# A change to a kernel

A Trainium2 kernel in raw Bass. Each change is traced through the code before it is run; then its result is given, and at the end why.

## The inputs

From the reference program:

~~~python
D_MODEL = 1024
BATCH = 1
SEQ = 512
DEPTH = 1
D_MIX = D_MODEL
A_HEADS = 8
A_HEAD_DIM = 64
A_WIDTH = A_HEADS * A_HEAD_DIM
IDX_HEADS = 8
IDX_DIM = 32
TOPK_MAX = 256
B_HEADS = 8
B_NOPE_DIM = 64
B_ROPE_DIM = 32
B_V_DIM = 64
B_WIDTH = B_HEADS * B_V_DIM
Q_LORA = 256
KV_LORA = 128
ROPE_THETA = 10000.0
Q_BLOCK = 128
DEEPNORM_ALPHA = (2 * DEPTH) ** 0.25
DEEPNORM_BETA = (8 * DEPTH) ** -0.25
LN_EPS = 1e-5
RMS_EPS = 1e-6
IN_SPLITS = (A_WIDTH, A_WIDTH, A_WIDTH, A_WIDTH, IDX_HEADS * IDX_DIM, IDX_DIM, IDX_HEADS,
             Q_LORA, KV_LORA, B_ROPE_DIM, B_WIDTH)
D_IN = sum(IN_SPLITS)
kernel_name = "hymba_dsa_mla_deepnorm_layer"
_drawn_inputs = setup_inputs
def setup_inputs(seed: int = 0) -> dict:
    key = jax.random.key(seed)
    ks = jax.random.split(key, 10)
    x = jax.random.normal(ks[0], (BATCH, SEQ, D_MODEL), jnp.float32)
    positions = jnp.broadcast_to(jnp.arange(SEQ, dtype=jnp.int32), (BATCH, SEQ))
    col_scale = jnp.concatenate([
        jnp.ones((2 * A_WIDTH,), jnp.float32),
        jnp.full((A_WIDTH,), DEEPNORM_BETA, jnp.float32),
        jnp.ones((D_IN - 3 * A_WIDTH,), jnp.float32)])
    w_in = jax.random.normal(ks[1], (DEPTH, D_MODEL, D_IN), jnp.float32) * (D_MODEL ** -0.5) * col_scale
    q_norm_g = 1.0 + 0.01 * jax.random.normal(ks[2], (DEPTH, Q_LORA), jnp.float32)
    w_uq = jax.random.normal(ks[3], (DEPTH, Q_LORA, B_HEADS * (B_NOPE_DIM + B_ROPE_DIM)), jnp.float32) * (Q_LORA ** -0.5)
    kv_norm_g = 1.0 + 0.01 * jax.random.normal(ks[4], (DEPTH, KV_LORA), jnp.float32)
    ukv_scale = jnp.concatenate([jnp.ones((B_NOPE_DIM,), jnp.float32),
                                 jnp.full((B_V_DIM,), DEEPNORM_BETA, jnp.float32)])
    w_ukv = (jax.random.normal(ks[5], (DEPTH, KV_LORA, B_HEADS, B_NOPE_DIM + B_V_DIM), jnp.float32)
             * (KV_LORA ** -0.5) * ukv_scale).reshape(DEPTH, KV_LORA, B_HEADS * (B_NOPE_DIM + B_V_DIM))
    w_out = jax.random.normal(ks[6], (DEPTH, D_MIX, D_MODEL), jnp.float32) * (D_MIX ** -0.5) * DEEPNORM_BETA
    ln_g = 1.0 + 0.01 * jax.random.normal(ks[7], (DEPTH, D_MODEL), jnp.float32)
    ln_b = 0.01 * jax.random.normal(ks[8], (DEPTH, D_MODEL), jnp.float32)
    return {"x": x, "positions": positions, "w_in": w_in, "q_norm_g": q_norm_g,
            "w_uq": w_uq, "kv_norm_g": kv_norm_g, "w_ukv": w_ukv, "w_out": w_out,
            "ln_g": ln_g, "ln_b": ln_b}
def setup_inputs(seed=0):
    import zlib
    import numpy as np
    out = dict(_drawn_inputs(seed))
    spreads = {}
    factors = {'q_norm_g': 8.0, 'w_uq': 3.33, 'kv_norm_g': 8.0, 'ln_g': 5.73, 'ln_b': 5.982}
    for name, (base, spread) in spreads.items():
        noise = np.random.default_rng([zlib.crc32(name.encode()), seed]).standard_normal(out[name].shape)
        drawn = base * np.exp(spread * noise) if base else spread * noise
        out[name] = __import__('jax').numpy.asarray(drawn.astype(out[name].dtype))
    for name, factor in factors.items():
        out[name] = (out[name] * factor).astype(out[name].dtype)
    return out
~~~

## The kernel

This version passes the check below. Parts that the changes do not touch are left out, as marked.

~~~python
import numpy as np
import concourse.bass as bass
from concourse import mybir
from contextlib import ExitStack
P = 128
SEQ, D_MODEL = 512, 1024
TT = SEQ // P
KT = D_MODEL // P
A_HEADS, A_DIM = 8, 64
A_WIDTH = A_HEADS * A_DIM
IDX_HEADS, IDX_DIM = 8, 32
TOP_K = min(256, SEQ // 4)
B_HEADS, NOPE, ROPE_D, V_DIM = 8, 64, 32, 64
# ... lines 14 to 18 left out
BANK = 512
FREQ_A, FREQ_B = A_DIM // 2, ROPE_D // 2
NEG = -3.0e38
TAKEN = -3.3e38
def build(nc, x, xT, positions, pos_row, freqs, w_in, q_norm_g, w_uq, kv_norm_g, w_ukv, w_out, ln_g, ln_b, out):
# ... lines 24 to 30 left out
    G_IDX, G_LAT, G_Q, G_K, G_V, G_GA, G_GB = range(7)
# ... lines 32 to 42 left out
    LOADS = [None if q in SPLIT_LOADS else w_cols(*FRONT[2 * q], FRONT[2 * q][1] + 2) for q in range(KT)]
# ... lines 44 to 60 left out
    ACC_GROUP = {g: n for n, g in enumerate((G_IDX, G_Q, G_K, G_V, G_GA, G_GB))}
    ORDER = [3, 2, 1, 0]
    HEADS = A_HEADS
# ... lines 64 to 70 stand in the diff
    def unit(u):
        if u < NU_A:
            n, r = divmod(u, BLOCK_UNITS)
            v, h = BLOCKS[n][r % 2], r // 2
        else:
            v, h = divmod(u, HEADS)
        m = ORDER[v % TT]
        return v, m, h, (m + 1) * P
    def turned_at(u):
        return [w for w in (u - A_T_LAG, u - T_LAG) if 0 <= w < NU and (w < NU_A) == (w == u - A_T_LAG)]
# ... lines 81 to 85 left out
    def sum_col(u):
        v, m, h, N = unit(u)
        return HEADS * (A_RANK.index(v) if v < TT else v) + h
    O_AFTER = [[turned_at(TURN_AT[i])[-1], NU_A + HEADS * (i + 1) + OT_AT - T_LAG + 1 if i < TT - 1 else NU] for i in range(TT)]
    slots = []
    for u in range(NU + 1):
        if u < NU:
            slots.append(u)
        for i in range(TT):
            for b in range(2):
                if u == O_AFTER[i][b]:
                    slots.append((i, b))
    OUT_AT = [NU_A + HEADS * (i + 1) + OT_AT + 2 for i in range(TT)]
# ... lines 99 to 107 stand in the diff
    x_hi = sb("x_hi", 0, [P, KT, SEQ], f32r)
    x_lo = sb("x_lo", 16, [P, KT, SEQ], f32r)
    qbT = sb("qbT", 0, [B_QK, B_HEADS, SEQ])
    kaT_swap = sb("kaT_swap", 178, [P, A_HEADS, SEQ], f32r)
    w_hi = sb("w_hi", 32, [P, RING, BANK], f32r)
    w_lo = sb("w_lo", 48, [P, RING, BANK], f32r)
    wo_hi = sb("wo_hi", 32, [P, KT, 2, BANK], f32r)
    w_raw = sb("w_raw", 64, [P, RING, BANK])
    wo_lo_a = sb("wo_lo_a", 64, [P, RING, BANK], f32r)
    qpe_tok = sb("qpe_tok", 76, [P, TT, B_HEADS * ROPE_D])
# ... lines 118 to 122 left out
    ik_hi = sb("ik_hi", 86, [P, SEQ], f32r)
    ik_lo = sb("ik_lo", 88, [P, SEQ], f32r)
    latT_hi = sb("latT_hi", 80, [P, QL_T + 1, SEQ], f32r)
# ... lines 126 to 132 stand in the diff
    y_last = sb("y_last", 0, [P, D_MODEL])
    x_raw = sb("x_raw", 98, [P, KT, SEQ])
    ik_st = sb("ik_st", 110, [P, TT, 4, IDX_DIM])
    kaT = sb("kaT", 98, [P, A_HEADS, SEQ], f32r)
    wo_raw_b = sb("wo_raw_b", 98, [P, KT // 2, 2, BANK])
    wo_lo_b = sb("wo_lo_b", 98, [P, KT // 2, 2, BANK], f32r)
# ... lines 139 to 147 left out
    kbT = sb("kbT", 114, [B_QK, B_HEADS, SEQ])
    relu = sb("relu", 130, [P, 4, BANK])
    vb = sb("vb", 130, [P, TT, B_HEADS * V_DIM])
    idx_tok = sb("idx_tok", 138, [P, TT, N_IDX])
    lat_tok = sb("lat_tok", 143, [P, TT, N_LAT])
    gate = sb("gate", 138, [P, TT, D_MODEL])
    warm = sb("warm", 154, [P, P])
# ... lines 155 to 176 stand in the diff
        return wo_lo_a[:, (C_OUT + 2 * k + half) % RING] if k < KT // 2 else wo_lo_b[:, k - KT // 2, half]
    def y_of(i):
        return y_last if i == TT - 1 else y
# ... lines 180 to 193 left out
    with ExitStack() as ctx:
        ps = ctx.enter_context(nc.psum_tensor("ps", [P, 8, BANK], f32))
        acc, side = ps[:, 0:4], ps[:, 4:8]
        ps_o, ps_y, ps_s, ps_pT = ps[:, 0:2], ps[:, 2:4], ps[:, 4:6], ps[:, 6:8]
        def sem(name):
            return ctx.enter_context(nc.semaphore(name))
# ... lines 200 to 230 left out
        q_low_ready, k_low_ready = sem("q_low_ready"), sem("k_low_ready")
        q_hi_ready, k_hi_ready = sem("q_hi_ready"), sem("k_hi_ready")
        bias_ready = sem("bias_ready")
# ... lines 234 to 243 stand in the diff
        out_ps_ready, out_ps_read, y_ready = sem("out_ps_ready"), sem("out_ps_read"), sem("y_ready")
        var_ready, rstd_ready = sem("var_ready"), sem("rstd_ready")
        dve_step = sem("dve_step")
        block = ctx.enter_context(nc.Block())
        F_IQ = TT
        F_IK = F_IQ + 2
        F_LOGIT = F_IK + 1
        LOGITS = [(m, (h,)) for m in (2, 3) for h in range(IDX_HEADS)] + [(1, (h, h + 4)) for h in range(4)]
        LOGITS_USED = [sum(len(heads) for m, heads in LOGITS[:i + 1]) for i in range(len(LOGITS))]
        F_LAT = F_LOGIT + len(LOGITS)
# ... lines 254 to 265 left out
        def wait_chunk_used(eng, c):
            g, k = divmod(c, KT)
            if c < N_MIXED - 1:
                eng.wait_ge(chunk_used, c + 1)
            elif c == N_MIXED - 1:
                eng.wait_ge(acc_ready, TT)
            elif c < 2 * KT - 1:
                eng.wait_ge(chunk_used, c)
            elif c == 2 * KT - 1:
                eng.wait_ge(side_ready, TT)
            elif k < KT - 1:
                eng.wait_ge(chunk_used, (KT - 1) * g + k + 1)
            else:
                eng.wait_ge(acc_ready, TT * (ACC_GROUP[g] + 1))
        def wait_tok(eng, g, m):
            if g == G_LAT:
                eng.wait_ge(side_read[m], 2)
            else:
                eng.wait_ge(acc_read[m], 2 * (ACC_GROUP[g] + 1))
        def low_part(eng, src, dst, h):
            rows, low = slice(A_DIM * (h % 2), A_DIM * (h % 2 + 1)), slice(A_DIM * (1 - h % 2), A_DIM * (2 - h % 2))
            return eng.tensor_tensor(dst[low, h, :], src[rows, h // 2, :], dst[rows, h, :], ALU.subtract)
        def out_ps(i, b):
# ... lines 289 to 295 stand in the diff
                eng.wait_ge(probsT_copied_dve, n)
            else:
                eng.wait_ge(probsT_copied, u + 1 - n)
        def copy_free(eng, u):
            if u < NU_A:
                if last_user(u) is not None:
                    eng.wait_ge(pv_done, 4 * (last_user(u) // 4 + 1))
# ... lines 303 to 332 stand in the diff
            blocks = [(b, h) for h in halves for b in range(len(PIECES[i]))] if i == 0 else \
                     [(b, h) for b in range(len(PIECES[i])) for h in halves]
# ... lines 335 to 337 left out
        def _(sp):
            def load(q):
# ... lines 340 to 342 left out
                if q in SPLIT_LOADS:
                    for c in (2 * q, 2 * q + 1):
                        g, k = FRONT[c]
                        src, n = w_cols(g, k, k + 1)
                        if c > 0:
                            sp.dma_start(w_raw[:, c % RING:c % RING + 1, 0:n], src).then_inc(w_loaded[q % RPAIR], 16)
                else:
                    src, n = LOADS[q]
                    sp.dma_start(w_raw[:, s:s + 2, 0:n], src).then_inc(w_loaded[q % RPAIR], 16)
# ... lines 352 to 423 left out
        def _(pool):
# ... lines 425 to 464 left out
            for m in range(TT):
# ... lines 466 to 471 left out
                src, t1, t2 = (v.rearrange("p (h a f) -> p h a f", a=2, f=FREQ_B)
                               for v in (qpe_tok[:, m, :], tmp[:, 0, 0:n], tmp[:, 1, 0:n]))
                cos, sin = (trig[:, j, m, :].unsqueeze(1).broadcast_to([P, B_HEADS, FREQ_B]) for j in (1, 0))
                for a in range(2):
                    pool.tensor_tensor(t1[:, :, a], src[:, :, a], cos, ALU.mult).then_inc(q_step, 1)
                    pool.tensor_tensor(t2[:, :, a], src[:, :, 1 - a], sin, ALU.mult).then_inc(q_step, 1)
                pool.wait_ge(q_step, 2 * (A_HEADS // 2) + 4 * (m + 1))
                pool.tensor_tensor(src[:, :, 0], t1[:, :, 0], t2[:, :, 0], ALU.subtract).then_inc(qpe_rotated, 1)
                pool.tensor_tensor(src[:, :, 1], t1[:, :, 1], t2[:, :, 1], ALU.add).then_inc(qpe_rotated, 1)
            def scale_gate(i):
                m = ORDER[i]
                pool.wait_ge(rinv_ready, i + 1)
                wait_tok(pool, G_GB, m)
                g3 = gate[:, m, A_WIDTH:].rearrange("p (h d) -> p h d", h=HEADS)
                pool.tensor_tensor(g3, g3, rinv.unsqueeze(2).broadcast_to([P, HEADS, V_DIM]), ALU.mult).then_inc(gate_scaled, 1)
            for i, k in enumerate(WO_ORDER):
# ... lines 488 to 496 left out
                if k < KT // 2:
                    pool.wait_ge(wo_hi_ready, 2 * i + 2)
                    for h in range(2):
                        pool.tensor_tensor(wo_lo(k, h), raw[h], wo_hi[:, k, h], ALU.subtract).then_inc(w_lo_ready, 1)
            def scale_gate_a(v):
                m = ORDER[v]
                pool.wait_ge(rinv_a_ready, A_RANK.index(v) // 2 + 1)
                wait_tok(pool, G_GA, m)
# ... lines 505 to 514 stand in the diff
                for h in range(2):
                    pool.tensor_tensor(wo_lo(k, h), wo_raw_b[:, k - KT // 2, h], wo_hi[:, k, h],
# ... lines 517 to 549 stand in the diff
        def _(act):
            act.dma_start(w_raw[:, 0:1, 0:N_IDX], w_cols(G_IDX, 0, 1)[0]).then_inc(first_loaded, 16)
# ... lines 552 to 555 left out
            def split_hi(c):
# ... lines 557 to 561 left out
                dst = w_hi[:, s, 0:n]
                if c >= RING:
                    wait_chunk_used(act, c - RING)
                act.activation(dst, w_raw[:, s, 0:n], ACT.Copy).then_inc(w_hi_ready, 1)
            def evac_group(g):
                dst = {G_IDX: idx_tok, G_LAT: lat_tok, G_Q: qT, G_K: kT, G_V: va}.get(g, gate)
# ... lines 568 to 573 left out
                if g == G_LAT:
                    for m in range(TT):
                        act.wait_ge(side_ready, m + 1)
                        act.activation(dst[:, m, 0:n], side[:, m, 0:n], ACT.Copy).then_inc(side_read[m], 2)
# ... lines 578 to 588 left out
            def idx_high(n):
                act.wait_ge(side_ready, n + 1)
                dst = iq_hi[:, n - F_IQ, :] if n < F_IK else ik_hi[:, :]
                act.activation(dst, side[:, n % 4, 0:SEQ - P if n < F_IK else SEQ], ACT.Copy).then_inc(idx_hi_ready, 1)
            def relu_unit(i):
                m, heads = LOGITS[i]
                n, N = F_LOGIT + i, len(heads) * (m + 1) * P
# ... lines 596 to 606 left out
            def high_parts(src, dst, i, done):
                for a in range(2):
                    rows = slice(A_DIM * a, A_DIM * (a + 1))
# ... lines 610 to 649 left out
            for m in range(TT):
                act.wait_ge(acc_ready, A_QPE + m + 1)
                act.activation(qpe_tok[:, m, :], acc[:, m, 0:B_HEADS * ROPE_D], ACT.Copy).then_inc(acc_read[m], 2)
            act.wait_ge(const_ready, 5)
            act.activation(unused, minus_half[:, 0:1], ACT.Exp)
            def exp_unit(u):
                N = unit(u)[3]
                act.wait_ge(masked_ready, u + 1)
                act.activation(probs[:, u % NPROBS, 0:N], probs[:, u % NPROBS, 0:N], ACT.Exp, bias=neg_max[:, u % 8:u % 8 + 1],
                               scale=-1.0, accum_out=row_sum[:, sum_col(u):sum_col(u) + 1]).then_inc(probs_ready, 1)
            for first, dst in ((A_QN, qbT), (A_KN, kbT)):
                for p in range(4):
                    act.wait_ge(acc_ready, first + p + 1)
                    act.activation(dst[0:NOPE, 2 * p, :], acc[0:NOPE, p], ACT.Copy).then_inc(acc_read[p], 1)
# ... lines 664 to 666 left out
            for m in range(TT):
                act.wait_ge(acc_ready, A_VB + m + 1)
                act.activation(vb[:, m, :], acc[:, m], ACT.Copy).then_inc(acc_read[m], 2)
            def copy_probsT(u):
                N = unit(u)[3]
                act.wait_ge(transposed, slot_of[u] + 1)
                dst = copy_free(act, u)
                act.activation(dst, ps_pT[:, slot_of[u] % 2, 0:N], ACT.Copy).then_inc(probsT_copied, 1)
            def copy_oT_hi(i, b):
                if i == 0 and b == 0:
                    act.wait_ge(wo_hi_ready, 2 * KT)
                if i >= 2 and b == 0:
# ... lines 679 to 710 stand in the diff
                        copy_probsT(w)
# ... lines 712 to 738 stand in the diff
            count = [0]
            def step(ins):
                ins.then_inc(dve_step, 1)
                count[0] += 1
                return count[0]
            def after(ins):
                dve.wait_ge(dve_step, step(ins))
            V = nc.vector
            def x_low(k):
                dve.wait_ge(x_loaded[k if k < 2 else 1 + k // 2], 16)
                dve.wait_ge(x_hi_ready if k > 0 else x0_hi_ready, max(k, 1))
                V.tensor_tensor(x_lo[:, k, :], x_raw[:, k, :], x_hi[:, k, :], ALU.subtract).then_inc(x_lo_ready, 1)
# ... lines 751 to 800 left out
            for m in range(TT):
                wait_tok(dve, G_LAT, m)
                for j, (a, b) in enumerate(((0, Q_LORA), (Q_LORA, Q_LORA + KV_LORA))):
                    src = lat_tok[:, m, a:b]
# ... lines 805 to 826 left out
            for i, (m, heads) in enumerate(LOGITS):
                N = (m + 1) * P
# ... lines 829 to 872 left out
            def qpe_blocks(m):
                dve.wait_ge(qpe_rotated, 2 * TT)
                V.transpose(qpe_blk[:, :, m, :], qpe_tok[:, m, :].rearrange("p (h d) -> p h d", d=ROPE_D)).then_inc(qpe_blocked, 1)
            def mask_unit(u):
                v, m, h, N = unit(u)
# ... lines 878 to 880 left out
                dve.wait_ge(scores_ready, u + 1)
                if u == 0:
                    dve.wait_ge(bias_ready, 1)
                if u >= NPROBS:
                    dve.wait_ge(transposed, slot_of[u - NPROBS] + 1)
                V.tensor_tensor_reduce(out=probs[:, u % NPROBS, 0:N], in0=ps_s[:, u % 2, 0:N], in1=bias, scale=-scale,
                                       scalar=3.0e38, op0=ALU.add, op1=ALU.min,
                                       accum_out=neg_max[:, u % 8:u % 8 + 1]).then_inc(masked_ready, 1)
            for first, dst in ((A_QN, qbT), (A_KN, kbT)):
                for p in range(4):
                    dve.wait_ge(acc_ready, first + p + 1)
                    V.tensor_copy(dst[0:NOPE, 2 * p + 1, :], acc[NOPE:P, p]).then_inc(acc_read[p], 1)
# ... lines 893 to 895 left out
            def copy_probsT(u):
                dve.wait_ge(transposed, slot_of[u] + 1)
                V.tensor_copy(copy_free(dve, u), ps_pT[:, slot_of[u] % 2, 0:unit(u)[3]]).then_inc(probsT_copied_dve, 1)
            def row_sums_a(n):
                dve.wait_ge(probs_ready, BLOCK_UNITS * (n + 1))
                if n > 0:
                    dve.wait_ge(gate_a_scaled, 2 * n)
                V.reciprocal(rinv_a, row_sum[:, BLOCK_UNITS * n:BLOCK_UNITS * (n + 1)]).then_inc(rinv_a_ready, 1)
            def gate_oaT(v):
                half = gate[:, ORDER[v], 0:A_WIDTH]
# ... lines 906 to 938 stand in the diff
                if b == 0:
                    dve.wait_ge(xres_loaded[i % 2], 16 * (i // 2 + 1))
# ... lines 941 to 943 left out
                V.scalar_tensor_tensor(out=v[:, cols], in0=x_res[:, i % 2, cols], scalar=ALPHA, in1=src,
                                       op0=ALU.mult, op1=ALU.add).then_inc(out_ps_read, 1)
                dve.wait_ge(out_ps_read, 2 * i + b + 1)
                n = BANK if i < TT - 1 else BANK // 2
                for a in range(cols.start // n, cols.stop // n):
                    step(V.bn_stats(stats[:, 6 * a:6 * a + 6], v[:, a * n:(a + 1) * n]))
            def ln_stats(i):
                dve.wait_ge(dve_step, count[0])
                after(V.bn_aggr(aggr[:, 0:2], stats[:, 0:12 if i < TT - 1 else 24]))
                V.tensor_scalar(aggr[:, 2:3], aggr[:, 1:2], LN_EPS, None, ALU.add).then_inc(var_ready, 1)
# ... lines 954 to 959 left out
            def ln_scale(i, b):
# ... lines 961 to 963 left out
                V.scalar_tensor_tensor(out=v[:, cols], in0=v[:, cols], scalar=rstd, in1=lnb[:, cols],
                                       op0=ALU.mult, op1=ALU.add).then_inc(y_ready, 1)
# ... lines 966 to 970 left out
            for u in range(NU):
                if u >= 2:
                    mask_unit(u)
# ... lines 974 to 984 stand in the diff
                    row_sums_a(u // BLOCK_UNITS - 1)
                if u - 1 in TURN_AT:
# ... lines 987 to 1018 stand in the diff
                pieces = range(len(PIECES[t]))
                for b in pieces:
# ... lines 1021 to 1027 left out
        def _(pe):
            mm = nc.tensor.matmul
            def products(dst, pairs, start, stop):
                for j, (a, b) in enumerate(pairs):
                    ins = mm(dst, a, b, start=start and j == 0, stop=stop and j == len(pairs) - 1)
# ... lines 1033 to 1035 left out
            def mixed_chunks():
                for step in range(N_MIXED + LO_LAG):
# ... lines 1038 to 1045 left out
                    if c >= 0:
# ... lines 1047 to 1050 left out
                        for m in range(TT):
                            t = slice(m * P, (m + 1) * P)
                            ins = products(front_bank(g, m), ((x_hi[:, k, t], w_lo[:, s, 0:n]), (x_lo[:, k, t], w_hi[:, s, 0:n])),
# ... lines 1054 to 1058 left out
            def latent_chunks():
                n = GROUPS[G_LAT][1]
                for c in range(N_MIXED, 2 * KT):
# ... lines 1062 to 1064 left out
                    for m in range(TT):
                        t = slice(m * P, (m + 1) * P)
                        wh, wl = w_hi[:, s, 0:n], w_lo[:, s, 0:n]
                        ins = products(front_bank(G_LAT, m), ((x_hi[:, k, t], wh), (x_hi[:, k, t], wl), (x_lo[:, k, t], wh)),
# ... lines 1069 to 1073 left out
            def group(g, beside=None):
                n = GROUPS[g][1]
                for k in range(KT):
# ... lines 1077 to 1080 left out
                    for m in range(TT):
# ... lines 1082 to 1090 left out
                        ins = products(acc[:, m, 0:n], pairs, k == 0, k == KT - 1)
# ... lines 1092 to 1129 left out
            def lat_transposes():
                pe.wait_ge(lat_normed, 2 * TT)
                for t in range(QL_T + 1):
                    bank = fill(F_LAT + t)
                    for m in range(TT):
                        ins = nc.tensor.transpose(bank[:, m * P:(m + 1) * P], lat_tok[:, m, t * P:(t + 1) * P], ident[:, :])
# ... lines 1136 to 1159 left out
            for m in range(TT):
                pe.wait_ge(acc_read[m], seen(A_QPE + m))
                t0 = slice(m * P, (m + 1) * P)
                for t in range(QL_T):
                    s = (C_UQP + t) % RING
                    ins = products(acc[:, m, 0:npe], ((latT_hi[:, t, t0], w_hi[:, s, 0:npe]), (latT_hi[:, t, t0], w_lo[:, s, 0:npe]),
                                                      (latT_lo[:, t, t0], w_hi[:, s, 0:npe])), t == 0, t == QL_T - 1)
                ins.then_inc(acc_ready, 1)
            for p in range(4):
                pe.wait_ge(acc_read[p], seen(A_QN + p))
                for t in range(QL_T):
                    s, cols = (C_UQN + t) % RING, slice(p * P, (p + 1) * P)
                    ins = products(acc[:, p], ((w_hi[:, s, cols], latT_hi[:, t, :]), (w_hi[:, s, cols], latT_lo[:, t, :]),
                                               (w_lo[:, s, cols], latT_hi[:, t, :])), t == 0, t == QL_T - 1)
                ins.then_inc(acc_ready, 1)
            def scores(u):
                v, m, h, N = unit(u)
# ... lines 1177 to 1182 left out
                if v < TT:
# ... lines 1184 to 1191 left out
                    ins = mm(ps_s[:, b, 0:N], qaT[:, h, t], kaT_swap[:, h, 0:N], start=False, stop=True)
                else:
# ... lines 1194 to 1198 left out
                    ins = mm(ps_s[:, b, 0:N], qbT[:, h, t], kbT[:, h, 0:N], start=True, stop=True)
                ins.then_inc(scores_ready, 1)
# ... lines 1201 to 1203 left out
            for p in range(4):
                pe.wait_ge(acc_read[p], seen(A_KN + p))
                s, cols = C_UKN % RING, slice(p * P, (p + 1) * P)
                products(acc[:, p], ((w_hi[:, s, cols], latT_hi[:, QL_T, :]), (w_hi[:, s, cols], latT_lo[:, QL_T, :]),
                                     (w_lo[:, s, cols], latT_hi[:, QL_T, :])), True, True).then_inc(acc_ready, 1)
            for m in range(TT):
                pe.wait_ge(acc_read[m], seen(A_VB + m))
                s, t0 = C_UKV % RING, slice(m * P, (m + 1) * P)
                products(acc[:, m], ((latT_hi[:, QL_T, t0], w_hi[:, s, :]), (latT_hi[:, QL_T, t0], w_lo[:, s, :]),
                                     (latT_lo[:, QL_T, t0], w_hi[:, s, :])), True, True).then_inc(acc_ready, 1)
            def slot(n):
                if n < 2:
# ... lines 1216 to 1226 stand in the diff
                bank = slot(slot_of[u])
                pe.wait_ge(probs_ready, u + 1)
                for j in range(m + 1):
                    ins = nc.tensor.transpose(bank[:, j * P:(j + 1) * P], probs[:, u % NPROBS, j * P:(j + 1) * P], ident[:, :])
                ins.then_inc(transposed, 1)
            def outputs(u):
                v, m, h, N = unit(u)
                if v < TT:
                    if u % 4 < 3:
                        return
                    if u % BLOCK_UNITS == 3:
                        for b in range(2):
                            bank = 2 * (u // BLOCK_UNITS) + b
                            pe.wait_ge(acc_read[bank], ACC_LAST[bank])
                        for t in range(TT):
                            wait_tok(pe, G_V, t)
                    for w in (u - 3, u - 2):
                        v, m, h, N = unit(w)
                        for a in range(2):
                            wait_copied(pe, w + 2 * a)
                        for j in range(m + 1):
                            for a in range(2):
                                ins = mm(oa_bank(v)[A_DIM * a:A_DIM * (a + 1), h // 2 * P:(h // 2 + 1) * P],
                                         va[:, j, (h + a) * A_DIM:(h + a + 1) * A_DIM],
                                         probsT[buffer_of(w + 2 * a)][:, j * P:(j + 1) * P], start=(j == 0), stop=(j == m))
# ... lines 1252 to 1272 stand in the diff
                if b == 0:
                    pe.wait_ge(gate_a_scaled, A_RANK.index(i) + 1)
                else:
                    pe.wait_ge(gate_scaled, i + 1)
                for j in range(4):
                    ins = nc.tensor.transpose(bank[:, j * P:(j + 1) * P], gate[:, m, (4 * b + j) * P:(4 * b + j + 1) * P], ident[:, :])
                ins.then_inc(transposed, 1)
            def out_products(i, a, z):
                last, steps = i == TT - 1, out_steps(i)
                for n in range(a, z):
                    b, k, j = steps[n]
                    first, final = n == steps.index((b, 0, 0)), n == steps.index((b, KT - 1, 2))
                    cols = PIECES[i][b]
                    half, wcols = cols.start // BANK, slice(cols.start % BANK, cols.start % BANK + cols.stop - cols.start)
                    if b == 0 and j in (0, 2) and k in (0, KT // 2):
                        pe.wait_ge((oT_hi_ready, None, oT_lo_ready)[j], 2 * i + 1 + (k > 0))
                    if i == 0 and n in (0, 3 * KT):
                        pe.wait_ge(w_lo_ready, C_OUT + (KT if n == 0 else 2 * KT))
                    if first:
                        if last:
# ... lines 1293 to 1299 stand in the diff
                            pe.wait_ge(out_ps_read, 2 * i - 1 + b)
                    o, w = ((0, wo_hi[:, k, half]), (0, wo_lo(k, half)), (1, wo_hi[:, k, half]))[j]
                    ins = mm(out_ps(i, b), oT[i % 2][:, o, k, :], w[:, wcols], start=first, stop=final)
                    if final:
                        ins.then_inc(out_ps_ready, 1)
            oT = (oT0, oT1)
            NSTEP = 6 * KT
            per = NSTEP // HEADS
            for u in range(NU + PV_LAG):
# ... lines 1309 to 1322 left out
                if 0 <= u - A_HALF_AT < 8:
                    out_products(0, 3 * (u - A_HALF_AT), 3 * (u - A_HALF_AT + 1))
                if 0 <= u - OUT_AT[0] - 2 < 6:
                    out_products(0, 3 * KT + 4 * (u - OUT_AT[0] - 2), 3 * KT + 4 * (u - OUT_AT[0] - 1))
                for t in range(1, TT - 1):
                    if 0 <= u - OUT_AT[t] < HEADS:
                        out_products(t, per * (u - OUT_AT[t]), per * (u - OUT_AT[t] + 1))
            done = per * (NU + PV_LAG - OUT_AT[TT - 2])
            out_products(TT - 2, done, NSTEP - LAST_STEPS)
# ... lines 1332 to 1355 stand in the diff
    from concourse.bass_utils import run_bass_kernel_spmd
    nc = bacc.Bacc("TRN2", target_bir_lowering=False, num_devices=1)
    a = {n: np.asarray(v) for n, v in inputs.items()}
    uq = a["w_uq"][0].reshape(Q_LORA, B_HEADS, B_QK)
    ukv = a["w_ukv"][0].reshape(KV_LORA, B_HEADS, NOPE + V_DIM)
    def parts(w, n):
        return np.concatenate([w[:, :, :n].reshape(w.shape[0], -1), w[:, :, n:].reshape(w.shape[0], -1)], axis=1)
    freq_a, freq_b = ((np.float32(10000.0) ** (-np.arange(0, d, 2, dtype=np.float32) / np.float32(d))).astype(np.float32)
                      for d in (A_DIM, ROPE_D))
# ... lines 1365 to 1387 left out
~~~

## The check

Each version is built for the chip and then run in the instruction-level simulator with its race detector on. The run must end, and the outputs must be finite and agree with the reference within bounds. A version can fail by a data race, a semaphore race, a deadlock, NaN or inf, wrong values, a read of memory that it has not written, or a refusal by the build. The simulator fills memory that was never written with NaN and refuses most reads of bytes that still belong to an earlier tile.

## Change 1, to the kernel above

~~~diff
--- before.py
+++ after.py
@@ -64,7 +64,6 @@
     NU_A = TT * HEADS
     NU = 2 * NU_A
     NPASS = 2 * TT
-    NPAIR = TT * B_HEADS // 2
     BLOCKS = [(0, 3), (1, 2)]
     A_RANK = [v for block in BLOCKS for v in block]
     BLOCK_UNITS = 2 * HEADS
@@ -99,9 +98,6 @@
     PIECES = [[slice(0, BANK), slice(BANK, D_MODEL)]] * (TT - 1) + [[slice(0, BANK), slice(BANK, BANK + BANK // 2),
                                                                     slice(BANK + BANK // 2, D_MODEL)]]
     slot_of = {x: n for n, x in enumerate(slots)}
-    VB_ORDER = [3, 0, 1, 2]
-    PAIR_AT = {NU_A + 2 * g + 2 + PV_LAG: g for g in range(NPAIR) if NU_A + 2 * g + 2 + PV_LAG < NU}
-    PAIRS_LATE = NPAIR - len(PAIR_AT)
     base = -(-nc.sbuf_base // 64) * 64
     def sb(name, kib, shape, dt=f32):
         return nc.alloc_sbuf_tensor_at(name, shape, dt, offset=base + int(kib * 1024))
@@ -126,7 +122,6 @@
     latT_lo = sb("latT_lo", 86, [P, QL_T + 1, SEQ], f32r)
     oT0 = sb("oT0", 80, [P, 2, KT, P], f32r)
     wo_early = sb("wo_early", 80, [P, 2, 2, BANK])
-    obT = sb("obT", 92, [P, B_HEADS // 2, P])
     tmp = sb("tmp", 94, [P, 2, BANK])
     qpe_blk = sb("qpe_blk", 94, [P, B_HEADS, TT, ROPE_D])
     y = sb("y", 94, [P, D_MODEL])
@@ -155,22 +150,19 @@
     va = sb("va", 154, [P, TT, A_WIDTH])
     qaT = sb("qaT", 162, [P, A_HEADS, SEQ], f32r)
     oT1 = sb("oT1", 24, [P, 2, KT, P], f32r)
-    probsT_b = sb("probsT_b", 162, [P, 3, 2, BANK], f32r)
-    vb_parts = [sb(f"vb_parts{j}", kib, [P, B_HEADS // 2, 4, V_DIM], f32r) for j, kib in enumerate((174, 196, 130, 88))]
+    probsT_b = sb("probsT_b", 162, [P, 8, BANK])
     probs = sb("probs", 16, [P, NPROBS, BANK])
     trig_tmp = sb("trig_tmp", 178, [P, 2, TT * FREQ_B])
     rope_tmp = sb("rope_tmp", 114, [P, 2, TT, (IDX_HEADS + 1) * IDX_DIM])
     probsT = [sb(f"probsT{j}", kib, [P, BANK]) for j, kib in enumerate((24, 26, 28, 30, 92, 88, 90, 94, 96))]
     causal = sb("causal", 194, [P, SEQ])
     score = sb("score", 196, [P, (2 + 3 + 4) * P])
-    half_sum = sb("half_sum", 200, [P, 2, 2, P])
     trig = sb("trig", 200.5, [P, 2, TT, FREQ_B])
     ident = sb("ident", 202, [P, P])
     kpe_tok = sb("kpe_tok", 202.5, [P, TT, ROPE_D])
     small = sb("small", 203, [P, 256])
     pos_i = sb("pos_i", 204, [P, TT], i32)
     freq_sb = sb("freq_sb", 204.25, [P, 2 + FREQ_B])
-    crossed = sb("crossed", 204.5, [P, 2, P])
     kpe_blk = sb("kpe_blk", 204.5, [P, TT, ROPE_D])
     SQ = 32
     def wo_lo(k, half):
@@ -234,10 +226,8 @@
         scores_ready, masked_ready, probs_ready = sem("scores_ready"), sem("masked_ready"), sem("probs_ready")
         transposed, probsT_copied, probsT_copied_dve = sem("transposed"), sem("probsT_copied"), sem("probsT_copied_dve")
         pv_done = sem("pv_done")
-        probsT_lo_ready = sem("probsT_lo_ready")
-        vb_hi_ready, vb_lo_dve, vb_lo_pool = sem("vb_hi_ready"), sem("vb_lo_dve"), sem("vb_lo_pool")
-        pair_read, pair_crossed, pair_merged = sem("pair_read"), sem("pair_crossed"), sem("pair_merged")
-        rinv_ready, gate_scaled, obT_ready = sem("rinv_ready"), sem("gate_scaled"), sem("obT_ready")
+        rinv_ready, gate_scaled = sem("rinv_ready"), sem("gate_scaled")
+        gate_b_turned, ob_ps_read = sem("gate_b_turned"), sem("ob_ps_read")
         o_ps_read, gate_a_scaled, gate_a_turned = sem("o_ps_read"), sem("gate_a_scaled"), sem("gate_a_turned")
         rinv_a_ready = sem("rinv_a_ready")
         oT_hi_ready, oT_lo_ready = sem("oT_hi_ready"), sem("oT_lo_ready")
@@ -289,7 +279,7 @@
             bank = (ps_s[:, 0], ps_s[:, 1], ps_o[:, 0])[b] if i == TT - 1 else ps_y[:, b]
             return bank[:, 0:PIECES[i][b].stop - PIECES[i][b].start]
         def by_dve(u):
-            return u < NU_A and u % 4 != ACT_COPY
+            return u < NU_A and u % 2 == 0
         def wait_copied(eng, u):
             n = sum(by_dve(w) for w in range(u + 1))
             if by_dve(u):
@@ -303,30 +293,17 @@
                 elif buffer_of(u) >= 7:
                     eng.wait_ge(qpe_placed, 16 * P // SQ)
                 return probsT[buffer_of(u)][:, 0:unit(u)[3]]
-            if u >= NU_A + 3:
-                eng.wait_ge(pv_done, u - 2)
-            return probsT_b[:, u % 3, 0, 0:unit(u)[3]]
-        def oaT(i):
-            return gate[:, ORDER[i], 0:A_WIDTH].rearrange("p (a b) -> p a b", a=4)
+            if u >= NU_A + 8:
+                eng.wait_ge(pv_done, 4 * ((u - 8) // 4 + 1))
+            return probsT_b[:, u % 8, 0:unit(u)[3]]
+        def oT_src(i, b):
+            return gate[:, ORDER[i], A_WIDTH * b:A_WIDTH * (b + 1)].rearrange("p (a b) -> p a b", a=4)
         def oa_bank(v):
             return (ps_o, ps_y)[A_RANK.index(v) // 2][:, A_RANK.index(v) % 2]
-        def pair_done(g):
-            return NU_A + 2 * (g + 1)
-        def merge_pair(eng, g):
-            eng.wait_ge(pair_crossed, 2 * (g + 1))
-            if g % 4 == 0 and g > 0:
-                eng.wait_ge(oT_lo_ready, 2 * (g // 4))
-            for a in range(2):
-                rows = slice(V_DIM * a, V_DIM * (a + 1))
-                eng.tensor_tensor(obT[rows, g % 4], half_sum[rows, g % 2, a], crossed[rows, g % 2],
-                                  ALU.add).then_inc(pair_merged, 1)
-                if g >= POOL_PAIRS:
-                    eng.wait_ge(pair_merged, 2 * g + a + 1)
         def oT_low(eng, i, b):
             dst = (oT0, oT1)[i % 2]
             eng.wait_ge(oT_hi_ready, 2 * i + b + 1)
-            src = oaT(i) if b == 0 else obT[:, :, :]
-            eng.tensor_tensor(dst[:, 1, 4 * b:4 * b + 4, :], src, dst[:, 0, 4 * b:4 * b + 4, :],
+            eng.tensor_tensor(dst[:, 1, 4 * b:4 * b + 4, :], oT_src(i, b), dst[:, 0, 4 * b:4 * b + 4, :],
                               ALU.subtract).then_inc(oT_lo_ready, 1)
         def out_steps(i):
             halves = ((0, KT // 2), (KT // 2, KT))
@@ -505,10 +482,6 @@
                 g3 = gate[:, m, 0:A_WIDTH].rearrange("p (h d) -> p h d", h=HEADS)
                 r = rinv_a[:, HEADS * (A_RANK.index(v) % 2):HEADS * (A_RANK.index(v) % 2 + 1)]
                 pool.tensor_tensor(g3, g3, r.unsqueeze(2).broadcast_to([P, HEADS, A_DIM]), ALU.mult).then_inc(gate_a_scaled, 1)
-            def vb_low_pool(j):
-                pool.wait_ge(vb_hi_ready, VB_ORDER.index(j) + 1)
-                pool.tensor_tensor(vb_parts[j][:, :, 1:3], vb[:, j, :].rearrange("p (q a d) -> p q a d", a=2, d=V_DIM),
-                                   vb_parts[j][:, :, 0:4:3], ALU.subtract).then_inc(vb_lo_pool, 1)
             def wo_low_b(k):
                 pool.wait_ge(raw_b_loaded[k - KT // 2], 16)
                 pool.wait_ge(wo_hi_ready, 2 * WO_ORDER.index(k) + 2)
@@ -517,33 +490,21 @@
                                        ALU.subtract).then_inc(w_lo_ready, 1)
             for v in BLOCKS[0]:
                 scale_gate_a(v)
-            vb_low_pool(3)
-            oT_low(pool, 0, 0)
-            vb_low_pool(2)
             for v in BLOCKS[1]:
                 scale_gate_a(v)
-            for k in range(KT // 2, KT - 2):
+            oT_low(pool, 0, 0)
+            for k in range(KT // 2, KT):
                 wo_low_b(k)
             def root(i):
                 pool.wait_ge(var_ready, i + 1)
                 pool.tensor_tensor(rstd, aggr[:, 2:3], minus_half[:, 0:1], ALU.pow).then_inc(rstd_ready, 1)
-            for g in range(POOL_PAIRS, NPAIR):
-                if g > 0 and g % 4 == 0:
-                    oT_low(pool, g // 4 - 1, 1)
-                merge_pair(pool, g)
-                if g <= 2:
-                    wo_low_b(KT - 3 + g)
-                if g == 1:
-                    scale_gate(0)
-                if g == 5:
-                    scale_gate(1)
-                if g == 8:
+            for i in range(TT):
+                scale_gate(i)
+                if i < TT - 1:
+                    oT_low(pool, i, 1)
+                if i == 1:
                     root(0)
-                if g == 9:
-                    scale_gate(2)
-                if g == NPAIR - 3:
-                    scale_gate(3)
-                    root(1)
+            root(1)
             root(2)
             root(3)
         @block.scalar
@@ -679,32 +640,14 @@
                     act.wait_ge(out_ps_ready, 2 * (i - 1))
                 if b == 0:
                     act.wait_ge(o_ps_read, A_RANK.index(i) + 1)
-                    src = oaT(i)
                 else:
-                    act.wait_ge(obT_ready, i + 1)
-                    src = obT[:, :, :]
-                act.activation((oT0, oT1)[i % 2][:, 0, 4 * b:4 * b + 4, :], src, ACT.Copy).then_inc(oT_hi_ready, 1)
-            def turn_gate(v):
-                n = slot_of[v, 0]
+                    act.wait_ge(ob_ps_read, i + 1)
+                act.activation((oT0, oT1)[i % 2][:, 0, 4 * b:4 * b + 4, :], oT_src(i, b), ACT.Copy).then_inc(oT_hi_ready, 1)
+            def turn_gate(i, b):
+                n = slot_of[i, b]
                 act.wait_ge(transposed, n + 1)
-                act.activation(gate[:, ORDER[v], 0:A_WIDTH], ps_pT[:, n % 2], ACT.Copy).then_inc(gate_a_turned, 1)
-            def vb_high(n):
-                j = VB_ORDER[n]
-                if n == 0:
-                    act.wait_ge(pv_done, BLOCK_UNITS)
-                if n == 1:
-                    act.wait_ge(scores_ready, NU_A)
-                    act.wait_ge(masked_ready, NU_A)
-                if j == 2:
-                    act.wait_ge(vb_lo_dve, 2)
-                act.activation(vb_parts[j][:, :, 0:4:3], vb[:, j, :].rearrange("p (q a d) -> p q a d", a=2, d=V_DIM),
-                               ACT.Copy).then_inc(vb_hi_ready, 1)
-            def cross_pair(g):
-                act.wait_ge(pair_read, g + 1)
-                if g >= 2:
-                    act.wait_ge(pair_merged, 2 * (g - 1))
-                act.activation(crossed[0:V_DIM, g % 2], half_sum[V_DIM:P, g % 2, 0], ACT.Copy).then_inc(pair_crossed, 1)
-                act.activation(crossed[V_DIM:P, g % 2], half_sum[0:V_DIM, g % 2, 1], ACT.Copy).then_inc(pair_crossed, 1)
+                act.activation(gate[:, ORDER[i], A_WIDTH * b:A_WIDTH * (b + 1)], ps_pT[:, n % 2],
+                               ACT.Copy).then_inc((gate_a_turned, gate_b_turned)[b], 1)
             for u in range(NU + T_LAG):
                 for w in turned_at(u):
                     if not by_dve(w):
@@ -712,27 +655,18 @@
                 i, j = divmod(u - NU_A, HEADS)
                 if 1 < i < TT and j == OT_AT:
                     copy_oT_hi(i - 1, 0)
-                g = PAIR_AT.get(u - 1)
-                if g is not None:
-                    cross_pair(g)
                 if 2 <= u < NU:
                     exp_unit(u)
                 if u == O_FIRST:
                     copy_oT_hi(0, 0)
                 if u in TURN_AT:
-                    turn_gate(TURN_AT.index(u))
-                if 0 < i < TT and j == OT_AT + 2:
+                    turn_gate(TURN_AT.index(u), 0)
+                if 0 < i < TT and j == OT_AT + 1:
+                    turn_gate(i - 1, 1)
+                if 0 < i < TT and j == OT_AT + 3:
                     copy_oT_hi(i - 1, 1)
-                if u == VB_EARLY:
-                    vb_high(0)
-                if u == NU_A:
-                    vb_high(1)
-                    vb_high(2)
-                if u == NU_A + 1:
-                    vb_high(3)
-            for g in range(NPAIR - PAIRS_LATE, NPAIR):
-                cross_pair(g)
             copy_oT_hi(TT - 1, 0)
+            turn_gate(TT - 1, 1)
             copy_oT_hi(TT - 1, 1)
         @block.vector
         def _(dve):
@@ -906,33 +840,16 @@
                 dve.wait_ge(gate_a_turned, A_RANK.index(v) + 1)
                 dve.wait_ge(pv_done, BLOCK_UNITS * (A_RANK.index(v) // 2 + 1))
                 V.tensor_tensor(half, oa_bank(v), half, ALU.mult).then_inc(o_ps_read, 1)
-            def probs_low(u):
-                N, w = unit(u)[3], u % 3
-                wait_copied(dve, u)
-                V.tensor_tensor(probsT_b[:, w, 1, 0:N], ps_pT[:, slot_of[u] % 2, 0:N], probsT_b[:, w, 0, 0:N],
-                                ALU.subtract).then_inc(probsT_lo_ready, 1)
-            def vb_low(n):
-                j = VB_ORDER[n]
-                dve.wait_ge(vb_hi_ready, n + 1)
-                V.tensor_tensor(vb_parts[j][:, :, 1:3], vb[:, j, :].rearrange("p (q a d) -> p q a d", a=2, d=V_DIM),
-                                vb_parts[j][:, :, 0:4:3], ALU.subtract).then_inc(vb_lo_dve, 1)
-            def read_pair(g):
-                dve.wait_ge(pv_done, pair_done(g))
-                bank = ps_o[:, g % 2].rearrange("p (h a t) -> p h t a", h=2, a=2)
-                if g >= 2:
-                    dve.wait_ge(pair_merged, 2 * (g - 1))
-                V.tensor_reduce(half_sum[:, g % 2], bank, mybir.AxisListType.X, ALU.add).then_inc(pair_read, 1)
             def row_sums(v):
                 dve.wait_ge(probs_ready, HEADS * (v + 1))
                 if v > TT:
                     dve.wait_ge(gate_scaled, v - TT)
                 V.reciprocal(rinv, row_sum[:, HEADS * v:HEADS * (v + 1)]).then_inc(rinv_ready, 1)
             def gate_obT(i):
-                n = slot_of[i, 1]
-                dve.wait_ge(transposed, n + 1)
-                dve.wait_ge(pair_merged, 8 * (i + 1))
-                V.tensor_tensor(obT[:, :, :], obT[:, :, :], ps_pT[:, n % 2].rearrange("p (a b) -> p a b", a=4),
-                                ALU.mult).then_inc(obT_ready, 1)
+                half = gate[:, ORDER[i], A_WIDTH:]
+                dve.wait_ge(gate_b_turned, i + 1)
+                dve.wait_ge(pv_done, NU_A + HEADS * (i + 1))
+                V.tensor_tensor(half, ps_o[:, i % 2], half, ALU.mult).then_inc(ob_ps_read, 1)
             def ln_residual(i, b):
                 cols, v = PIECES[i][b], y_of(i)
                 src = out_ps(i, b)
@@ -974,11 +891,6 @@
                 for w in turned_at(u):
                     if by_dve(w):
                         copy_probsT(w)
-                if u - T_LAG >= NU_A:
-                    probs_low(u - T_LAG)
-                if u == NU_A + 1:
-                    vb_low(1)
-                    vb_low(2)
                 v, j = divmod(u, HEADS)
                 i = v - TT
                 if u in (BLOCK_UNITS + 2, NU_A + 2):
@@ -987,32 +899,23 @@
                     gate_oaT(TURN_AT.index(u - 1))
                 if v > TT and j == 2:
                     row_sums(v - 1)
-                if PET_AT <= u < PET_AT + TT:
-                    qpe_blocks(u - PET_AT)
+                if u in PET_AT:
+                    qpe_blocks(PET_AT.index(u))
                 if 1 < i and j == OT_AT:
                     oT_low(V, i - 1, 0)
-                if 0 < i and j == OT_AT + 1:
+                if 0 < i and j == OT_AT + 2:
                     gate_obT(i - 1)
-                if u in PAIR_AT:
-                    read_pair(PAIR_AT[u])
-                if u - 1 in PAIR_AT and PAIR_AT[u - 1] < POOL_PAIRS:
-                    merge_pair(V, PAIR_AT[u - 1])
                 for t in range(TT - 2):
                     for at_u, take in ln_schedule(t):
                         if at_u == u:
                             take()
             late = [take for at_u, take in ln_schedule(TT - 3) if at_u >= NU]
-            probs_low(NU - 2)
-            read_pair(NPAIR - 3)
-            probs_low(NU - 1)
             row_sums(NPASS - 1)
             for take in late[:-2]:
                 take()
-            read_pair(NPAIR - 2)
+            oT_low(V, TT - 1, 0)
             for take in late[-2:]:
                 take()
-            read_pair(NPAIR - 1)
-            oT_low(V, TT - 1, 0)
             gate_obT(TT - 1)
             oT_low(V, TT - 1, 1)
             for t in range(TT - 2, TT):
@@ -1216,11 +1119,9 @@
                     pe.wait_ge(side_read[2 + n], SIDE_LAST[2 + n])
                 elif not isinstance(slots[n - 2], int):
                     i, b = slots[n - 2]
-                    pe.wait_ge(*((gate_a_turned, A_RANK.index(i) + 1), (obT_ready, i + 1))[b])
-                elif slots[n - 2] < NU_A:
+                    pe.wait_ge(*((gate_a_turned, A_RANK.index(i) + 1), (gate_b_turned, i + 1))[b])
+                else:
                     wait_copied(pe, slots[n - 2])
-                else:
-                    pe.wait_ge(probsT_lo_ready, slots[n - 2] - NU_A + 1)
                 return ps_pT[:, n % 2]
             def transposes(u):
                 v, m, h, N = unit(u)
@@ -1252,21 +1153,22 @@
                                 if j == m:
                                     ins.then_inc(pv_done, 1)
                     return
-                g, a = divmod(u - NU_A, 2)
-                if a == 0:
-                    if g < 2:
-                        pe.wait_ge(o_ps_read, g + 1)
-                    else:
-                        pe.wait_ge(pair_read, g - 1)
-                    if g == 0:
-                        pe.wait_ge(vb_lo_dve, 2)
-                        pe.wait_ge(vb_lo_pool, 2)
-                pe.wait_ge(probsT_lo_ready, u - NU_A + 1)
-                for j in range(m + 1):
-                    ins = mm(ps_o[:, g % 2, 2 * P * a:2 * P * (a + 1)],
-                             vb_parts[j][:, h // 2, 2 * a:2 * a + 2].rearrange("p a d -> p (a d)"),
-                             probsT_b[:, u % 3, :, j * P:(j + 1) * P], start=(j == 0), stop=(j == m))
-                ins.then_inc(pv_done, 1)
+                i = v - TT
+                if h % 4 < 3:
+                    return
+                if h == 3:
+                    pe.wait_ge(*((o_ps_read, i + 1) if i < 2 else (ob_ps_read, i - 1)))
+                for w in (u - 3, u - 1):
+                    for a in range(2):
+                        wait_copied(pe, w + a)
+                    h = unit(w)[2]
+                    for j in range(m + 1):
+                        for a in range(2):
+                            ins = mm(ps_o[A_DIM * a:A_DIM * (a + 1), i % 2, h // 2 * P:(h // 2 + 1) * P],
+                                     vb[:, j, (h + a) * V_DIM:(h + a + 1) * V_DIM],
+                                     probsT_b[:, (w + a) % 8, j * P:(j + 1) * P], start=(j == 0), stop=(j == m))
+                            if j == m:
+                                ins.then_inc(pv_done, 1)
             def o_transposes(i, b):
                 m = ORDER[i]
                 bank = slot(slot_of[i, b])
@@ -1293,7 +1195,7 @@
                             if b < 2:
                                 pe.wait_ge(masked_ready, NU)
                             else:
-                                pe.wait_ge(pair_read, NPAIR - 1)
+                                pe.wait_ge(ob_ps_read, TT - 1)
                         elif i == 0:
                             pe.wait_ge(o_ps_read, 3 + b)
                         else:
@@ -1332,24 +1234,21 @@
             o_transposes(TT - 1, 1)
             out_products(TT - 2, NSTEP - LAST_STEPS, NSTEP)
             out_products(TT - 1, 0, 3 * KT * len(PIECES[TT - 1]))
-LAST_STEPS = 12
+LAST_STEPS = 30
 NWARM = 9
 LO_LAG = 1
 T_LAG, PV_LAG = 2, 4
 NPROBS = 4
-OT_AT = 5
+OT_AT = 4
 POS_ROWS_AT, Q_TURN_AT, K_TURN_AT = 12, 19, 23
 ROWS_AT, Q_HIGH_AT, K_HIGH_AT = 2, 3, 2
 Q_LOW_AT = 45
-PET_AT = 3
+PET_AT = [4, 6, 8, 10]
 WO_ORDER = (1, 2, 3, 4, 5, 6, 7, 0)
-O_FIRST = 33
+O_FIRST = 35
 TURN_AT = [28, 36, 38, 30]
 A_T_LAG, A_PV_LAG = 3, 5
-ACT_COPY = 3
-VB_EARLY = 22
-A_HALF_AT = 41
-POOL_PAIRS = 1
+A_HALF_AT = 40
 Q_ROTATE_AT = [32, 35, 38, 41]
 def kernel(**inputs):
     import concourse.bacc as bacc
~~~

### Trace

1. The diff in order.
- `NPAIR`, `VB_ORDER`, `PAIR_AT` and `PAIRS_LATE` are removed.
- `obT`, `vb_parts`, `half_sum` and `crossed` are removed. `probsT_b` becomes eight fp32 slots at 162 KiB.
- Semaphores of the pair scheme are removed. `gate_b_turned` and `ob_ps_read` are added.
- `by_dve` alternates units. `copy_free` uses `u % 8` for B units. `oT_src` reads `gate` for both halves.
- Pool: `scale_gate_a` for all, `oT_low(0,0)`, four `wo_low_b`, then a loop of `scale_gate`/`oT_low`/`root`.
- ACT: `turn_gate(i, b)` serves both halves; `vb_high` and `cross_pair` go.
- DVE: `gate_obT` multiplies `ps_o[:, i % 2]` into `gate`; `probs_low`, `vb_low` and `read_pair` go.
- PE: `slot` waits, B `outputs` in groups of four heads, and one wait for the last output piece.
- Constants: `LAST_STEPS` 12→30, `OT_AT` 5→4, `PET_AT` a list, `O_FIRST` 35, `A_HALF_AT` 40.

2. `probsT_b` space. Its size is 8 × 512 × 4 = 16 KiB, at 162..178, the same bytes as `qaT` (162, 16 KiB). Could a copy land while `qaT` is still read? The first B copy (u=32) waits `transposed`; that transpose waits `probs_ready` 33, which follows `scores(32)`, issued after the A scores. The Trainium skill's tensor engine page says that matmuls start and complete in program order, so the `qaT` reads are over. Closed.

3. Slot reuse: u=40 waits `pv_done` ≥ 4·(32//4+1) = 36. Units 32..35 are multiplied by `outputs(35)`, raising `pv_done` from 32 to 36. For u=63, (55//4+1)·4 = 56, which covers units through 55. That is exact.

4. Is `vb` written before PE reads it directly? ACT copies `vb[:, m]` with `acc_read[m]` +2. PE waits `acc_read[bank]` to `ACC_LAST[bank]` for banks 0,1 at u=3 and 2,3 at u=19. `ACC_LAST` is left out; VB is the last printed use of `acc`. No failure can be shown here.

5. B `outputs` operands: u=35 gives h=3, so w = 32 and 34, with heads (0,1) and (2,3). Stationary `vb` is [128,64], moving is [128,128], output is partitions 64a..64a+63, columns h//2·128. Starts for a=0 and a=1 fall in different quadrants, and a later head pair's start comes after the earlier pair is complete. By the skill's PSUM page, bits are cleared per bank and quadrant, so no partial sum is lost. Every head adds one to `pv_done`, reaching 64 at u=63.

6. Bank handover. i=0 waits `o_ps_read` 1 (`gate_oaT(0)`, bank 0), i=1 waits 2 (`gate_oaT(3)`, bank 1), i=2 waits `ob_ps_read` 1, i=3 waits 2. Each is the reader of that bank. The last piece in `ps_o[:, 0]` waits `ob_ps_read` 3, the reader for i=2. Closed.

7. `turn_gate` and slots. For b=1 the slot comes after unit 32+8(i+1)+4−2+1 = 43 for i=0. ACT copies w=43 at u=45, then turns at j=5, also u=45. The next occupant of that bank waits `gate_b_turned` i+1. `gate_obT(0)` at u=46 waits `gate_b_turned` 1 and `pv_done` 40; ACT copies at u=47 after `ob_ps_read` 1. The orders agree.

8. `oT_lo_ready` is raised by Pool (0,0),(0,1),(1,1),(2,1) and DVE (1,0),(2,0),(3,0),(3,1). Can DVE's (1,0) at u=52 stand in for Pool's (0,1)? DVE first needs `mask_unit(52)`, hence `scores(52)`. PE waits for `oT_lo_ready` 2 at u=48..50, in the k≥4 block of row 0, before those scores if `scores(u)` sits in trip u (those lines are left out). Pool's (1,1) follows `ob_ps_read` 2, which DVE raises after its (1,0). No fault is shown.

9. `PET_AT`: `qpe_blocks(3)` now runs at DVE u=10. If buffers rotate by nine (`buffer_of` is left out), the first guarded copies are u=7 (ACT at trip 10) and u=8 (DVE at 11). `mask_unit(10)` needs `scores(10)` and `transposed` of unit 6, neither of which needs copy 7. No cycle is shown.

10. `OT_AT` and `LAST_STEPS`. `OUT_AT[2]` = 32+24+4+2 = 62. The loop runs u up to NU+PV_LAG−1 = 67, with `per` = 48//8 = 6. `out_products(2, ...)` thus issues:
- u=62: 0..5; u=63: 6..11; u=64: 12..17
- u=65: 18..23; u=66: 24..29; u=67: 30..35

So `done = per * (NU + PV_LAG - OUT_AT[TT - 2])` = 6·6 = 36.

11. The tail then runs `out_products(TT - 2, done, NSTEP - LAST_STEPS)`, which is range(36, 18) and empty. After `o_transposes(3, 1)` comes `out_products(TT - 2, 18, 48)`. Do steps 18..35 run twice? Nothing in the printed loop stops that. With the old numbers, `OUT_AT[2]` = 63, `done` = 30, then 30..36 and 36..48: each step once. The new numbers repeat 18 steps.

12. Effect of the repeat. Row 2 has two pieces of 24 steps, ordered by b and then k half. Steps 18..23 are the closing half of the k≥4 block of b=0, with `start` false. They are issued a second time into `ps_y[:, 0]`. Step 23 is `steps.index((0, KT-1, 2))`, so `final` holds again and `out_ps_ready` gets an extra increment. Step 24 has `start` true.

13. Semaphore values: after rows 0 and 1, `out_ps_ready` is 4. First step 23 gives 5 at u=65; the repeated step 23 gives 6; step 47 gives 7. The DVE wait before the residual is among the left-out lines of `ln_residual`; the numbering of the printed waits (`2 * (i - 1)`) puts it at 2i+b+1, thus 5 for b=0 and 6 for b=1. The wait for 5 is met before the repeat, so DVE's read of `ps_y[:, 0]` has no order against PE's second writes. The 6 is met by the repeated step 23, so the read of `ps_y[:, 1]` is unordered against steps 24..47. `o_transposes(3,1)` precedes both and orders neither. The skill's PSUM page treats an engine read against a matmul write in one bank and quadrant as a collision.

14. Row 3's counts are also one early. Independently of the hidden wait, six products of row 2 are issued twice.

15. Weighing: the attention rewrite itself traces through. The repeat of steps 18..35 is certain on every schedule. It gives an unordered PSUM read and write during the run, met before the final comparison could show wrong values. The forecast is a data race, with wrong values as the next likeliest.

Verdict before the run: it fails with a data race (chance of passing: 3 in 100).

### Result

The version failed with a semaphore race.

~~~text
SemaphoreRace: DVE (I-2105) increments semaphore 188:oT_lo_ready from 6 to 7 and is not ordered after PE (I-4092)'s wait for it >= 6, which can be met by Pool (I-653) (incremented it to 6) and also by this update: on hardware the wait may pass after either.
~~~

## Trying a fix

PE's wait for `oT_lo_ready` 6 belongs to row 2's k≥4 block; Pool's sixth increment is `oT_low(pool, 2, 1)`, DVE's seventh is `oT_low(V, TT - 1, 0)`. Before the change that DVE call followed `read_pair(NPAIR - 1)`, hence `pv_done` 64 from PE's trip 67. Moved ahead of `late[-2:]`, it waits only for `oT_hi_ready` 7, which orders it after neither Pool's sixth increment nor, likely, the wait at trip 65. The increment must follow that wait. Behind `gate_obT(TT - 1)` an existing wait for `pv_done` 64 supplies this. Steps 10 to 14 found a separate slip, mended too: `done` is 36, but `NSTEP - LAST_STEPS` is 18, so steps 18..35 run twice and may repeat this wait. `LAST_STEPS` 12 removes the overlap.

~~~diff
--- before.py
+++ after.py
@@ -914,8 +914,8 @@
             for take in late[:-2]:
                 take()
-            oT_low(V, TT - 1, 0)
             for take in late[-2:]:
                 take()
             gate_obT(TT - 1)
+            oT_low(V, TT - 1, 0)
             oT_low(V, TT - 1, 1)
             for t in range(TT - 2, TT):
@@ -1235,5 +1235,5 @@
             out_products(TT - 2, NSTEP - LAST_STEPS, NSTEP)
             out_products(TT - 1, 0, 3 * KT * len(PIECES[TT - 1]))
-LAST_STEPS = 30
+LAST_STEPS = 12
 NWARM = 9
 LO_LAG = 1
~~~

Increment seven now follows `pv_done` 64, raised in PE trip 67, after row 2's wait. With `LAST_STEPS` 12 the tail issues range(36, 36), then 36..47, so each product runs once and `out_ps_ready` reaches 6 after row 2. `gate_obT(TT - 1)` needs nothing from the moved subtraction, so no cycle is expected. The left-out layer-norm schedule and a later hidden fault are the remaining risks; a pass is likely. Chance of passing: 82 in 100.

The patched version passed the check.

The pass confirms that the two hunks together suffice; neither was run alone, and the patched version was not run on a chip. The move cures the race through the waits in `gate_obT`: besides `pv_done` 64, its `gate_b_turned` 4 follows `o_transposes(TT - 1, 1)`, which PE issues after its loop and so after row 2's wait. It gives up the subtraction's place ahead of `late[-2:]`. The try's "The increment must follow that wait" is stricter than the rule: an increment ordered after Pool's sixth is safe too. A DVE wait for `oT_lo_ready` 6 directly before the call, in the place that change 1 gave it, would supply that order. Trip 65 for PE's wait rests on left-out lines, as does trip 67 for `outputs(63)`.

## Why change 1 failed

For a wait for at least a count, on a semaphore that each increment raises by 1 as here, a later increment must be ordered after the wait or after the increments that it counted. Before the change, `merge_pair(pool, 12)` stood behind a wait for `oT_lo_ready` 6, and `read_pair(NPAIR - 2)` waited `pair_merged` 26, so the second order held too. The Trainium skill's overview has engines synchronize only through semaphores: a chip could read `oT0[:, 1, 4:8]` stale (not run).

The trace in hindsight. Step 8 went wrong. It listed the increments correctly, tested only two neighbouring pairs (DVE's (1,0) after Pool's (0,1), and Pool's (1,1) after DVE's (1,0)), and closed with "No fault is shown". The last row was not tried. Comparing the two `oT_hi_ready` waits, 6 for Pool's (2,1) and 7 for DVE's (3,0), would have shown the gap, as would listing the waits lost with `merge_pair` and `read_pair`.

Steps 10 and 11 recount correctly, and the patched version's `LAST_STEPS = 12` issues each step once. Step 15's "the attention rewrite itself traces through" was false, since the rewrite is what dropped the order between the two engines. The forecast of a data race missed as well: the run stopped at a semaphore race on `oT_lo_ready`. What the repeat alone would report is not run.

To carry over. When a change removes a block whose waits also ordered two engines that raise one semaphore, by 1 each time, check each wait for at least a count on it, the last row included: every increment that the wait does not count must be ordered after the wait or after the increments that it counts.
